# A change to a kernel

A Trainium2 kernel in raw Bass. Each change is traced through the code before it is run; then its result is given, and at the end why.

## The inputs

From the reference program:

~~~python
D_MODEL = 1024
BATCH = 1
SEQ = 256
DEPTH = 2
GRID_W = 64
CTX_LEN = 256
HEAD_DIM = 64
Q_BLOCK = 128
ROPE_BASE = 10000.0
EPS = 1e-6
NEG_INF = -1e30
N_MOD = 9
FFN_RES = 0.5
D_FF = 2816
MLA_HEADS = 8
MLA_Q_RANK = 256
MLA_KV_RANK = 128
MLA_NOPE = 64
MLA_ROPE = 32
MLA_V = 64
GQA_HEADS = 8
GQA_KV_HEADS = 2
SWA_HEADS = 8
SWA_KV_HEADS = 2
WINDOW = 128
NA_HEADS = 8
NA_ROWS = 8
NA_COLS = 16
N_AB = (DEPTH + 1) // 2
N_CD = DEPTH // 2
AB_IN = MLA_Q_RANK + MLA_KV_RANK + MLA_ROPE + (GQA_HEADS + 2 * GQA_KV_HEADS) * HEAD_DIM
AB_OUT = MLA_HEADS * MLA_V + GQA_HEADS * HEAD_DIM
CD_IN = (SWA_HEADS + 2 * SWA_KV_HEADS) * HEAD_DIM + 3 * NA_HEADS * HEAD_DIM
CD_OUT = (SWA_HEADS + NA_HEADS) * HEAD_DIM
kernel_name = 'hybrid_mla_gqa_swa_na_macaron_dit'
_drawn_inputs = setup_inputs
def setup_inputs(seed: int = 0) -> dict:
    key = jax.random.key(seed)
    ks = jax.random.split(key, 24)
    f32 = jnp.float32
    def nrm(k, shape, fan_in, s=1.0):
        return jax.random.normal(k, shape, f32) * (s * fan_in ** -0.5)
    def gain(k, shape):
        return 1.0 + 0.1 * jax.random.normal(k, shape, f32)
    return {
        'x': jax.random.normal(ks[0], (BATCH, SEQ, D_MODEL), f32),
        'c': jax.random.normal(ks[1], (BATCH, D_MODEL), f32),
        'ctx': jax.random.normal(ks[2], (BATCH, CTX_LEN, D_MODEL), f32),
        'c_ctx': jax.random.normal(ks[3], (D_MODEL,), f32),
        'ada_w': nrm(ks[4], (DEPTH, D_MODEL, N_MOD * D_MODEL), D_MODEL, 0.5),
        'ada_b': 0.02 * jax.random.normal(ks[5], (DEPTH, N_MOD * D_MODEL), f32),
        'norm_g': gain(ks[6], (DEPTH, 6, D_MODEL)),
        'ffn_w_gate': nrm(ks[7], (DEPTH, 2, D_MODEL, D_FF), D_MODEL),
        'ffn_w_up': nrm(ks[8], (DEPTH, 2, D_MODEL, D_FF), D_MODEL),
        'ffn_w_down': nrm(ks[9], (DEPTH, 2, D_FF, D_MODEL), D_FF),
        'ab_w_in': nrm(ks[10], (N_AB, D_MODEL, AB_IN), D_MODEL),
        'mla_q_norm': gain(ks[11], (N_AB, MLA_Q_RANK)),
        'mla_w_uq': nrm(ks[12], (N_AB, MLA_Q_RANK, MLA_HEADS * (MLA_NOPE + MLA_ROPE)), MLA_Q_RANK),
        'mla_kv_norm': gain(ks[13], (N_AB, MLA_KV_RANK)),
        'mla_w_ukv': nrm(ks[14], (N_AB, MLA_KV_RANK, MLA_HEADS * (MLA_NOPE + MLA_V)), MLA_KV_RANK),
        'gqa_q_norm': gain(ks[15], (N_AB, HEAD_DIM)),
        'gqa_k_norm': gain(ks[16], (N_AB, HEAD_DIM)),
        'ab_w_out': nrm(ks[17], (N_AB, AB_OUT, D_MODEL), AB_OUT),
        'cd_w_in': nrm(ks[18], (N_CD, D_MODEL, CD_IN), D_MODEL),
        'swa_sink': jax.random.normal(ks[19], (N_CD, SWA_HEADS), f32),
        'na_rpb': 0.1 * jax.random.normal(ks[20], (N_CD, NA_HEADS, 2 * NA_ROWS - 1, 2 * NA_COLS - 1), f32),
        'cd_w_out': nrm(ks[21], (N_CD, CD_OUT, D_MODEL), CD_OUT),
    }
def setup_inputs(seed=0):
    import zlib
    import numpy as np
    out = dict(_drawn_inputs(seed))
    spreads = {}
    factors = {'mla_q_norm': 5.154,
     'gqa_q_norm': 7.663,
     'gqa_k_norm': 5.726,
     'swa_sink': 8.0,
     'na_rpb': 8.0}
    for name, (base, spread) in spreads.items():
        noise = np.random.default_rng([zlib.crc32(name.encode()), seed]).standard_normal(out[name].shape)
        drawn = base * np.exp(spread * noise) if base else spread * noise
        out[name] = jnp.asarray(drawn.astype(out[name].dtype))
    for name, factor in factors.items():
        out[name] = (out[name] * factor).astype(out[name].dtype)
    return out
~~~

## The kernel

This version passes the check below. Parts that the changes do not touch are left out, as marked.

~~~python
import concourse.bass as bass
from concourse import mybir
from contextlib import ExitStack
import numpy as np
F32 = mybir.dt.float32
F32R = mybir.dt.float32r
ALU = mybir.AluOpType
ACT = mybir.ActivationFunctionType
AX_X = mybir.AxisListType.X
P = 128
D = 1024
KD = D // P
LAT = 256
CTX = 256
NT = LAT + CTX
# ... lines 16 to 18 left out
EPS = 1e-6
UW = 2048
UF = UW // KD
GU_STEPS = DFF // UF
DOWN_UNITS = NF * D // UW
ADA_W = 512
ADA_CH = ADA_W // P
ADA_K = 2
ADA_PCS = KD // ADA_K
# ... lines 28 to 34 stand in the diff
QK = 96
MLA_SCALE = float(QK) ** -0.5
HD_SCALE = float(HD) ** -0.5
GRID = 64
NEG = -1e30
C_ADAB, C_NORM, C_C, C_CC, C_QN, C_KVN, C_GQ, C_GK = 0, 144, 240, 248, 256, 258, 259, 260
N_COLS = 264
K_ID, K_ONE, K_KEEP = 0, 128, 256
M_BLK, M_P64, M_P96, M_C64, M_S64, M_C96, M_S96, M_END0 = 0, 128, 256, 384, 640, 896, 1152, 1408
M_SWA, M_NA, M_END1 = 1408, 1920, 1984
def constants():
# ... lines 46 to 49 left out
    blk = np.arange(P) // HD
    m[:, M_BLK:M_BLK + P] = blk[:, None] == blk[None, :]
    for o in range(P):
        first = o % HD < HD // 2
# ... lines 54 to 63 left out
    a64, a32 = angles(HD).T, angles(32).T
# ... lines 65 to 76 left out
class Steps:
# ... lines 78 to 81 left out
    def at(self, *name):
        return self.value[name]
    def did(self, sem, instruction, *name):
        self.next += 1
        assert self.value[name] == self.next, name
        instruction.then_inc(sem, 1)
def mixer_tokens(layer, block):
    tok = []
    tiles = 4 if layer == 0 else 2
    items = [(p, e, t) for p in range(8) for e in range(2) for t in range(tiles)]
    def prep(p):
# ... lines 93 to 112 left out
        else:
            out += [("proj", "dq", p)]
# ... lines 115 to 117 left out
    if layer == 0:
        tok += [("proj", "cq", 0), ("proj", "cq", 1), ("split", 2), ("proj", "ckv", 0), ("proj", "kr", 0),
                ("split", 3), ("rank", "cq", 0), ("rank", "ckv", 0), ("rope", "kr", 0), ("dup", "kr", 0)]
        tok += [("ada", block * ADA_PCS + j) for j in range(ADA_PCS)]
        tok += [("proj", "va", t) for t in range(4)]
        tok += [("flip", block)]
    else:
        tok += [("proj", "ck", 0), ("rope", "ck", 0), ("dup", "ck", 0), ("proj", "cv", 0), ("split", 2)]
        for u in range(2):
            tok += [("proj", "dv", 2 * u), ("proj", "dv", 2 * u + 1), ("split", 3 + u)]
        for u in range(2):
            tok += [("proj", "dk", 2 * u), ("proj", "dk", 2 * u + 1), ("split", 5 + u)]
# ... lines 130 to 133 left out
    pieces = ADA_MIX[layer] * ADA_PCS
    pieces0 = extra = ADA_PCS if layer == 0 else 0
    for i in range(len(items) + 1):
        if i < len(items):
            if i % per_pair == per_pair - 1:
                waiting = prep(i // per_pair + 2) if i // per_pair + 2 < 8 else []
            tok.append(("prob", i))
            if flip is not None:
                tok.append(("flip", flip))
                flip = None
            left = (per_pair - 2 - i) % per_pair + 1
            for _ in range(-(-len(waiting) // left)):
                tok.append(waiting.pop(0))
            while flip is None and extra < min(pieces, pieces0 + -(-(i + 1) * (pieces - pieces0) // (len(items) - 8))):
                tok.append(("ada", block * ADA_PCS + extra))
# ... lines 149 to 151 left out
            if i + 2 < len(items):
                tok.append(("score", i + 2))
            tok.append(("turn", i))
        if i >= 1:
            tok.append(("value", i - 1))
            p, e, t = items[i - 1]
            if e == 1 and t == tiles - 1:
                tok.append(("out", p))
    if flip is not None:
        tok.append(("flip", flip))
    assert extra == pieces
    return tok, items
def pe_steps(t, layer):
    k = t[0]
    if k == "rank":
        return [("sum",) + t[1:]]
    if k == "norm":
        return [("sum",) + t[1:]]
    if k in ("proj", "rope", "score", "turn", "value"):
        return [t]
# ... lines 172 to 177 stand in the diff
        if k == "rank":
            out += [("hi", t[1], c) for c in range(n)]
        return out
    if k == "score":
        return [("exp", t[1])] + ([("sinkexp", t[1])] if layer == 1 and t[1] < 16 else [])
# ... lines 183 to 186 left out
    return []
def dve_steps(t, layer):
    k = t[0]
    if k == "proj":
        return [t]
# ... lines 192 to 197 stand in the diff
        return [("sin",) + t[1:], ("cos",) + t[1:], t]
    if k == "dup":
        return [t]
    if k == "score":
        out = [("bias", t[1])] if layer == 1 else []
# ... lines 203 to 208 stand in the diff
        return out + [("inv", t[1]), ("prob", t[1])]
    if k == "out":
        return [t]
    return []
def dit_kernel(nc, x, c, ctx_x, c_ctx, ada_w, ada_b, norm_g, ffn_w_gate, ffn_w_up, ffn_w_down,
# ... lines 214 to 216 left out
    with es:
        def sb(name, shape, dt=F32):
            return es.enter_context(nc.sbuf_tensor(name, shape, dt))
        def sem(name):
            return es.enter_context(nc.semaphore(name))
        X = sb("X", [P, KD, NT])
# ... lines 223 to 230 left out
        T = [sb(f"T{i}", [P, NT]) for i in range(4)]
        cst = sb("cst", [P, K_KEEP])
        cols = sb("cols", [P, N_COLS])
# ... lines 234 to 240 left out
        rcol = T[3][:, 0:NT // P]
        rinv = T[3][:, NT // P:2 * (NT // P)]
        spare = sb("spare", [P, 1])
        nmax = sb("nmax", [P, DEEP])
        psum_ = sb("psum_", [P, DEEP])
        pinv = sb("pinv", [P, DEEP])
        smax = sb("smax", [P, DEEP])
        sexp = sb("sexp", [P, DEEP])
# ... lines 249 to 260 left out
        with ExitStack() as m0:
            def sm(name, shape, dt=F32):
                return m0.enter_context(nc.sbuf_tensor(name, shape, dt))
            sm("keep0", [P, KD, 2, NT])
            mc0 = sm("mc0", [P, M_END0])
            kdup0 = [sm(f"kdup0{g}", [P, NT]) for g in range(2)]
            va = sm("va", [P, 4, 512])
            vb = sm("vb", [P, 4, P])
            cqn = sm("cqn", [P, 2, 2, NT], F32R)
            ckvn = sm("ckvn", [P, 2, NT], F32R)
            qh0 = [sm(f"qh0{i}", [P, NT]) for i in range(4)]
# ... lines 272 to 277 stand in the diff
                return m1.enter_context(nc.sbuf_tensor(name, shape, dt))
            sm("keep1", [P, KD, 2, NT])
            mc1 = sm("mc1", [P, M_END1])
            toe = sm("toe", [P, 8, 6, GRID])
            kdup1 = [sm(f"kdup1{g}", [P, NT]) for g in range(2)]
            dk = sm("dk", [P, 4, NT])
            dv = sm("dv", [P, 4, 512])
            cv = sm("cv", [P, 4, P])
            qh1 = [sm(f"qh1{i}", [P, LAT]) for i in range(2)]
            p1 = [sm(f"p1{i}", [P, NT]) for i in range(2)]
            pt1 = [sm(f"pt1{i}", [P, 4, P]) for i in range(2)]
        A = sb("A", [P, NF, 2, NT], F32R)
        probs = ([p0, T[2], T[3]], p1 + [T[2]])
        kbuf = {"bk": kh0[0], "ck": T[3]}
        pro_his = [pro_hi, wsp[1][:, :, :].rearrange("p h (k n) -> p (h k) n", n=ADA_W)]
        rows = T[0][:, 0:3 * P].rearrange("p (a b) -> p a b", a=3)
        outs = Ysb[:, 0:4, :].rearrange("p (t a) n -> p t (a n)", t=2)
        ps = [es.enter_context(nc.psum_tensor(f"ps{b}", [P, 512], F32)) for b in range(8)]
        rpb_win = nc.dram_tensor("rpb_win", (8, 7, GRID, 127), F32).ap()
# ... lines 297 to 340 left out
        x_ready = sem("x_ready")
        xd_ready = sem("xd_ready")
        ht_ready = sem("ht_ready")
        hv_ready = sem("hv_ready")
        hh_ready = sem("hh_ready")
# ... lines 346 to 351 stand in the diff
        toe_ready = sem("toe_ready")
        pe_step = sem("pe_step")
        act_step = sem("act_step")
        dve_step = sem("dve_step")
        ot_done = sem("ot_done")
# ... lines 357 to 361 left out
        for l in range(LAYERS):
            for kind in ("ffn0", "mix", "ffn1"):
                phase.append(base)
                base += 2 * GU_STEPS + DOWN_UNITS if kind != "mix" else MIX_IN[l] + 4
        phase.append(base)
# ... lines 367 to 387 left out
        for r in range(1, 6):
            ada_norm[r] = block
            block += 1
            if r % 3 == 1:
                ada_first.append(block)
                block += ADA_MIX[r // 3]
        assert ADA_PRO + block == ADA_ALL
        plans = []
        pe0 = act0 = dve0 = 0
        for l in range(LAYERS):
            toks, items = mixer_tokens(l, ada_first[l])
            pe = Steps([s for t in toks for s in pe_steps(t, l)], pe0)
            ac = Steps([s for t in toks for s in act_steps(t, l)], act0)
            dv_ = Steps([s for t in toks for s in dve_steps(t, l)], dve0)
            plans.append((toks, items, pe, ac, dv_))
            pe0, act0, dve0 = pe.end, ac.end, dv_.end
        unit_end = [
            {0: ("proj", "cq", 1), 1: ("proj", "kr", 0), 2: ("proj", "q", 7), 3: ("proj", "k", 7),
             4: ("proj", "bv", 0), 5: ("proj", "bq", 5), 6: ("proj", "bq", 7)},
            {0: ("proj", "cv", 0), 1: ("proj", "dv", 1), 2: ("proj", "dv", 3), 3: ("proj", "dk", 1),
             4: ("proj", "dk", 3), 5: ("proj", "cq", 1), 6: ("proj", "cq", 3), 7: ("proj", "dq", 5),
             8: ("proj", "dq", 7)},
        ]
        def work_order(l):
            o = []
# ... lines 413 to 418 stand in the diff
                    o.append((t, "dve", ("sin",) + t[1:]))
            return o
        work = [work_order(l) for l in range(LAYERS)]
        B_WORK, B_ADA, B_S, B_PT, B_O = (0, 1), 2, (3, 4, 5), 6, 7
        B_ADA_NORM = 6
        def work_bank(l, name):
            i = [u[0] for u in work[l]].index(name)
            return ps[B_WORK[i % len(B_WORK)]]
# ... lines 427 to 459 left out
        def _(sp):
# ... lines 461 to 469 left out
            for r, g in ((3, gqa_q_norm), (4, gqa_k_norm)):
                for h in range(2):
                    sp.dma_start(rows[r:r + 1, 2, h * HD:(h + 1) * HD], g).then_inc(rows_in, 16)
# ... lines 473 to 484 left out
            def load(n, src, k):
                dst = raw[n % 2][:, 0:src.shape[1] * src.shape[2]].rearrange("p (k n) -> p k n", k=k)
                sp.dma_start(dst, src).then_inc(w_in[n % 2], 16)
# ... lines 488 to 491 left out
            def ffn(n0, l, s):
# ... lines 493 to 495 left out
                if n0 == 0:
# ... lines 497 to 504 left out
                    with sp.Fori(0, ADA_FFN) as i:
                        for j in range(ADA_PCS):
                            sp.wait_ge(ada_mm, ADA_PCS * i + j + 1)
                            kk = ADA_K * ((2 + j) % ADA_PCS)
                            src = ada_cols[0][:, kk:kk + ADA_K, bass.ds((ADA_PRO + (2 + j) // ADA_PCS) * ADA_W + i * ADA_W, ADA_W)]
                            sp.dma_start(ada_raw[:, j % 2, :, :], src).then_inc(ada_in[j % 2], 16)
# ... lines 511 to 533 left out
            for l in range(LAYERS):
                ffn(phase[3 * l], l, 0)
                mc = (mc0, mc1)[l]
# ... lines 537 to 548 left out
                sp.dma_start(mc[:], consts[:, K_KEEP:K_KEEP + mc.shape[1]]).then_inc(mix_in, 16)
                mixer_unit(2)
                mixer_unit(3)
                for t in plans[l][0]:
# ... lines 553 to 562 left out
        def _(pool):
            def residual(b):
                w = NW_POST[b]
                for ch in range(POOL_CH):
                    pool.wait_ge(upd_ready, KD * b + ch + 1)
                    pool.tensor_tensor(X[:, ch, 0:w], X[:, ch, 0:w], Ysb[:, ch, 0:w], ALU.add).then_inc(x_ready, 1)
# ... lines 569 to 572 left out
                    pool.tensor_tensor(H[:, ch, 1, 0:w], h_whole[:, ch, 1, 0:w], H[:, ch, 0, 0:w].bitcast(F32), ALU.subtract).then_inc(hl_ready, 1)
            low(0)
            for h in range(8):
                src = bass.AP(tensor=na_rpb.tensor, offset=na_rpb.offset + h * 465 + 4 * 31 + 15 - 63,
                              ap=[[31, 7], [0, GRID], [1, 127]])
# ... lines 578 to 583 stand in the diff
            low(3)
            residual(3)
            low(4)
            pool.wait_ge(win_in, 16 * 8)
            pool.wait_ge(y_done, 8 * 4)
            for half in range(2):
                for h in range(8):
                    src = bass.AP(tensor=rpb_win.tensor,
                                  offset=rpb_win.offset + h * 7 * GRID * 127 + (1 - half) * GRID * 127 + 63,
                                  ap=[[126, GRID], [GRID * 127, 6], [1, GRID]])
                    pool.dma_start(toe[half * GRID:(half + 1) * GRID, h, :, :], src).then_inc(toe_in, 16)
# ... lines 595 to 597 left out
            for h in range(8):
                pool.tensor_tensor(toe[:, h, :, :], toe[:, h, :, :], mask, ALU.add).then_inc(toe_ready, 1)
# ... lines 600 to 603 left out
        def _(pe):
            mm = nc.tensor.matmul
            def mm3(o, w, v, start, stop):
                mm(o, w[0], v[0], start=start, stop=False)
                mm(o, w[0], v[1], start=False, stop=False)
                return mm(o, w[1], v[0], start=False, stop=stop)
            def hl(t, k, c0, c1):
                return t[:, k, 0, c0:c1], t[:, k, 1, c0:c1]
            def ada_piece(slot, j, bank, split):
                for kk in range(ADA_K):
# ... lines 614 to 616 left out
                    if split:
                        mm(o, sS[:, k, :], ada_hi[:, kk, :], start=start, stop=False)
                        last = mm(o, sS[:, k, :], ada_lo[:, slot, kk, :], start=False, stop=stop)
                    else:
                        last = mm(o, sT[:, k, :], ada_raw[:, slot, kk, :], start=start, stop=stop)
                last.then_inc(ada_mm, 1)
            def ada_fold(bank, ch, row):
                return mm(ps[bank][:, 2 * ch:2 * ch + 2], row, fold[:], start=True, stop=True)
# ... lines 625 to 628 left out
            def sum_sq(ready, used, bank, b, ch, w):
                pe.wait_ge(ready, KD * b + ch + 1)
                for t in range(w // P):
                    last = mm(ps[bank][:, t * SUM_W:(t + 1) * SUM_W], T[ch % 2][:, t * P:(t + 1) * P], ones[:, 0:SUM_W],
                              start=ch == 0 and t == 0, stop=ch == KD - 1, skip_group_check=True)
                last.then_inc(used, 1)
            def spread_inv(n, bank, w):
                pe.wait_ge(diag_ready, n)
                mm(ps[bank][:, 0:w], ones, T[2][:, 0:w], start=True, stop=True).then_inc(spread, 1)
# ... lines 638 to 727 left out
            def mixer(l, b):
                toks, items, st, ac, dv_ = plans[l]
                n0 = phase[b]
                mc = (mc0, mc1)[l]
                qh, kh, pp, pt = (qh0, kh0, probs[0], pt0) if l == 0 else (qh1, None, probs[1], pt1)
# ... lines 733 to 750 left out
                def work_free(name):
                    i = [u[0] for u in work[l]].index(name) - len(B_WORK)
                    if i >= 0:
                        _, eng, reader = work[l][i]
                        pe.wait_ge(act_step if eng == "act" else dve_step, (ac if eng == "act" else dv_).at(*reader))
                first_proj = work[l][0][0]
                for t in toks:
                    k = t[0]
                    if k == "proj":
                        work_free(t)
                        h_waits = t is first_proj
                        o = work_bank(l, t)
# ... lines 763 to 769 left out
                        elif what == "va":
                            W = use(3)
                            pe.wait_ge(dve_step, dv_.at("lo", "ckv", 0))
                            wv = [W[h][:, 0, :].rearrange("p (h e) -> p h e", e=P)[:, :, HD:P] for h in range(2)]
                            last = mm3(o[:, 0:512].rearrange("p (h e) -> p h e", e=HD),
                                       [ckvn[:, h, j * P:(j + 1) * P] for h in range(2)], wv, True, True)
                        elif what == "q":
                            W = use(2)
                            pe.wait_ge(dve_step, dv_.at("lo", "cq", 1))
# ... lines 779 to 781 left out
                        elif what == "k":
                            W = use(3)
                            pe.wait_ge(dve_step, dv_.at("lo", "ckv", 0))
                            last = mm3(o[0:HD, 0:NT], [W[h][:, 0, j * P:j * P + HD] for h in range(2)],
                                       [ckvn[:, h, :] for h in range(2)], True, True)
                        elif what in ("bk", "ck"):
                            last = features(o[:, 0:NT], use(4 if l == 0 else 0), 0, P, NT, h_waits)
                        elif what in ("bv", "cv"):
                            W = use(4 if l == 0 else 0)
                            for tt in range(4):
                                last = by_token(o[:, tt * P:(tt + 1) * P], W, P, P, tt)
                        elif what == "bq":
                            last = features(o[:, 0:NT], use(5 + (j - 4) // 2), (j % 2) * P, P, NT)
                        elif what == "dv":
                            W = use(1 + j // 2)
                            for tt in range(2):
                                last = by_token(o[:, tt * 256:(tt + 1) * 256], W, 0, 256, 2 * (j % 2) + tt)
                        elif what == "dk":
                            last = features(o[:, 0:NT], use(3 + j // 2), (j % 2) * P, P, NT)
                        elif what == "cq":
                            last = features(o[:, 0:LAT], use(5 + j // 2), (j % 2) * P, P, LAT)
                        elif what == "dq":
                            last = features(o[:, 0:LAT], use(7 + (j - 4) // 2), (j % 2) * P, P, LAT)
                        st.did(pe_step, last, *t)
                    elif k in ("rank", "norm"):
# ... lines 807 to 812 stand in the diff
                            last = mm(work_bank(l, name)[:, 0:NT], lw, T[i][:, 0:NT], start=i == 0, stop=i == n - 1)
                        st.did(pe_step, last, *name)
                    elif k == "ada":
                        pe.wait_ge(*ada_landed(t[1]))
                        if t[1] % ADA_PCS == 0:
                            pe.wait_ge(mod_ready, t[1] // ADA_PCS + 1)
# ... lines 819 to 824 left out
                    elif k == "rope":
                        work_free(t)
                        what, j = t[1:]
                        ax = work_bank(l, t)
                        if what == "q":
                            pe.wait_ge(dve_step, dv_.at("proj", "q", j))
                            last = mm(ax[0:QK, 0:LAT], mc[0:QK, M_P96:M_P96 + QK], qh[j % 4][0:QK, 0:LAT], start=True, stop=True)
                        elif what == "kr":
                            pe.wait_ge(dve_step, dv_.at("proj", "kr", 0))
# ... lines 834 to 840 stand in the diff
                        i = t[1]
                        p, e, tt = items[i]
                        if i >= DEEP:
                            pe.wait_ge(act_step, ac.at("exp", i - DEEP))
                        if l == 0 and p < 4:
                            h = 2 * p + e
                            pe.wait_ge(dve_step, max(dv_.at("rope", "q", h), dv_.at("proj", "k", h), dv_.at("dup", "kr", 0)))
                            lhs, rhs = qh[h % 4][0:QK, :], kh[h % 4][0:QK, :]
                        else:
                            g = slice(e * HD, (e + 1) * HD)
                            if l == 0 or p < 4:
                                need = ("rope", "bq" if l == 0 else "cq", p)
                                rhs = kd_[(p % 4) // 2][g, :]
                            else:
                                need = ("proj", "dq", p)
                                rhs = dk[g, p - 4, :]
                            pe.wait_ge(dve_step, dv_.at(*need))
                            lhs = qh[p % 2][g, :]
                        k0_ = 0 if tt < 2 else LAT
                        last = mm(ps[B_S[i % DEEP]][:, k0_:NT], lhs[:, tt * P:(tt + 1) * P], rhs[:, k0_:NT], start=True, stop=True)
                        st.did(pe_step, last, *t)
                    elif k == "turn":
                        i = t[1]
                        tt = items[i][2]
                        pe.wait_ge(dve_step, dv_.at("prob", i))
                        if i == 0:
                            pe.wait_ge(mod_ready, ada_norm[b] + 2)
                        if i >= 1:
                            pe.wait_ge(act_step, ac.at("turn", i - 1))
                        for kt in range(0 if tt < 2 else 2, 4):
                            last = nc.tensor.transpose(ps[B_PT][:, kt * P:(kt + 1) * P], pp[i % DEEP][:, kt * P:(kt + 1) * P], ident)
                        st.did(pe_step, last, *t)
                    elif k == "value":
                        i = t[1]
                        p, e, tt = items[i]
                        pe.wait_ge(act_step, ac.at("turn", i))
                        if e == 0 and tt == 0 and p:
                            pe.wait_ge(dve_step, dv_.at("out", p - 1))
                        if l == 0:
                            v, c0 = (va, (2 * p + e) * HD) if p < 4 else (vb, ((p - 4) // 2) * HD)
                        else:
                            v, c0 = (cv, (p // 2) * HD) if p < 4 else (dv, (2 * (p - 4) + e) * HD)
                        first = 0 if tt < 2 else 2
                        for kt in range(first, 4):
                            last = mm(ps[B_O][e * HD:(e + 1) * HD, tt * P:(tt + 1) * P], v[:, kt, c0:c0 + HD],
                                      pt[i % 2][:, kt, :], start=kt == first, stop=kt == 3)
                        st.did(pe_step, last, *t)
                pe.wait_ge(dve_step, dv_.at("out", 7))
# ... lines 889 to 950 left out
        def _(act):
            A_ = nc.scalar.activation
# ... lines 953 to 960 left out
            def post(b):
                w = NW_POST[b]
                A_(spare[:], epsc[:], ACT.Sqrt)
                for ch in range(KD):
# ... lines 965 to 967 left out
                    A_(T[ch % 2][:, 0:w], Ysb[:, ch, 0:w], ACT.Square).then_inc(sq1_ready, 1)
                act.wait_ge(sq1_used, KD * (b + 1))
                A_(rcol[:, 0:w // P], ps[SS1][:, 0:SUM_W * w // P:SUM_W], ACT.Sqrt, bias=epsc[:, 0:1], scale=1.0 / D).then_inc(root_ready, 1)
            def pre(r):
                w = NW_PRE[r]
                for ch in range(KD):
# ... lines 974 to 979 left out
                    A_(T[ch % 2][:, 0:w], X[:, ch, 0:w], ACT.Square).then_inc(sq2_ready, 1)
                act.wait_ge(sq2_used, KD * (r + 1))
                A_(rcol[:, 0:w // P], ps[SS2][:, 0:SUM_W * w // P:SUM_W], ACT.Sqrt, bias=epsc[:, 0:1], scale=1.0 / D).then_inc(root_ready, 1)
# ... lines 983 to 999 left out
                for ch in range(KD):
                    act.wait_ge(ht_ready, KD * r + ch + 1)
                    for s in range(w // LAT):
                        c_ = slice(s * LAT, (s + 1) * LAT)
                        last = A_(h_whole[:, ch, 1, c_], h_whole[:, ch, 1, c_], ACT.Identity,
                                  bias=mod[:, m0_ + ch, s:s + 1], scale=scol[:, ch, s:s + 1])
# ... lines 1006 to 1016 left out
            def gate_up(q, n0, w):
                def steps(lo_, hi_, with_ada):
                    with act.Fori(lo_, hi_) as i:
                        for j in range(2):
# ... lines 1021 to 1024 left out
                            A_(T[j][:, 0:w], ps[j][:, 0:w], ACT.Silu).then_inc(silu_done, 1)
# ... lines 1026 to 1028 left out
                        for j in range(2):
                            act.wait_ge(prod_done, q * NF + 2 * i + j + 3)
                            copy(A[:, bass.ds(2 * i + j, 1), 0, 0:w].rearrange("p a n -> p (a n)"), T[j][:, 0:w]).then_inc(ahi_done, 1)
# ... lines 1032 to 1053 left out
                    split_hi(n1 + units + 1, y_done, KD * (b + 1))
            def mixer(l, b):
                toks, items, pe, st, dv_ = plans[l]
                n0 = phase[b]
                pp, pt = probs[l], (pt0, pt1)[l]
                for t in toks:
# ... lines 1060 to 1065 stand in the diff
                        for i in range(n):
                            act.wait_ge(dve_step, dv_.at("proj", t[1], i if t[1] == "cq" else t[2]))
                            name = ("square", t[1], t[2], i)
                            st.did(act_step, A_(T[i][:], src[i][:], ACT.Square), *name)
                        act.wait_ge(pe_step, pe.at("sum", t[1], t[2]))
                        d_ = {"cq": 2 * P, "ckv": P}.get(t[1], HD)
                        st.did(act_step, A_(Rm[:], work_bank(l, ("sum", t[1], t[2]))[:, 0:NT], ACT.Sqrt, bias=epsc[:, 0:1], scale=1.0 / d_), "root", *t[1:])
                        if k == "rank":
                            for i in range(n):
                                act.wait_ge(dve_step, dv_.at("scaled", t[1], i))
                                dst = cqn[:, i, 0, :] if t[1] == "cq" else ckvn[:, 0, :]
                                st.did(act_step, copy(dst, src[i][:]), "hi", t[1], i)
                    elif k == "score":
                        i = t[1]
# ... lines 1080 to 1089 stand in the diff
                                                bias=nmax[:, i % DEEP:i % DEEP + 1]), "sinkexp", i)
                    elif k == "ada":
                        if (t[1] + 1) % ADA_PCS == 0:
                            ada_row(t[1] + 1, B_ADA)
                    elif k == "turn":
                        i = t[1]
                        a = 0 if items[i][2] < 2 else 2
                        act.wait_ge(pe_step, pe.at("turn", i))
                        if i >= 2:
                            act.wait_ge(pe_step, pe.at("value", i - 2))
                        st.did(act_step, copy(pt[i % 2][:, a:4, :].rearrange("p a n -> p (a n)"), ps[B_PT][:, a * P:NT]), "turn", i)
                    elif k == "out":
                        p = t[1]
                        w = NW_POST[b]
                        act.wait_ge(pe_step, pe.at("value", (p + 1) * (8 if l == 0 else 4) - 1))
                        st.did(act_step, copy(A[:, p, 0, 0:w], ps[B_O][:, 0:w]), "out", p)
            act.sem_inc(silu_done, 2)
            act.wait_ge(cols_ready, 3)
            for s, c0 in ((0, C_C), (1, C_CC)):
                A_(sT[:, :, s], cols[:, c0:c0 + KD], ACT.Silu).then_inc(s_ready, 1)
# ... lines 1110 to 1112 left out
            A_(spare[:], epsc[:], ACT.Sqrt)
# ... lines 1114 to 1134 left out
        def _(dve):
            TT, STT, TS = nc.vector.tensor_tensor, nc.vector.scalar_tensor_tensor, nc.vector.tensor_scalar
# ... lines 1137 to 1144 left out
            def ada_out(block, bank):
# ... lines 1146 to 1149 left out
                TT(mod[:, m, :], got, bias, ALU.add).then_inc(mod_ready, 1)
# ... lines 1151 to 1160 left out
            def gain(ins):
                gains[0] += 1
                ins.then_inc(gain_ready, 1)
            def post(b, inv):
# ... lines 1165 to 1182 left out
                for ch in range(POOL_CH, KD):
                    TT(X[:, ch, 0:w], X[:, ch, 0:w], Ysb[:, ch, 0:w], ALU.add).then_inc(xd_ready, 1)
            def pre(r, inv):
# ... lines 1186 to 1198 left out
                for ch in range(KD):
                    TT(h_whole[:, ch, 1, 0:w], X[:, ch, 0:w], R[:, 0:w], ALU.mult).then_inc(ht_ready, 1)
# ... lines 1201 to 1209 left out
            def gate_up(q, n0, w, l, s):
                def steps(lo_, hi_, with_ada):
                    with dve.Fori(lo_, hi_) as i:
# ... lines 1213 to 1218 left out
                        for j in range(2):
                            dve.wait_ge(up_done, q * NF + 2 * i + j + 1)
                            dve.wait_ge(silu_done, q * NF + 2 * i + j + 3)
                            TT(T[j][:, 0:w], ps[2 + j][:, 0:w], T[j][:, 0:w], ALU.mult).then_inc(prod_done, 1)
# ... lines 1223 to 1225 left out
                        for j in range(2):
# ... lines 1227 to 1229 left out
                            TT(o, T[j][:, 0:w], hi.bitcast(F32), ALU.subtract).then_inc(alo_done, 1)
# ... lines 1231 to 1250 left out
            def mixer(l, b):
                toks, items, pe, ac, st = plans[l]
                n0 = phase[b]
                mc = (mc0, mc1)[l]
                qh, kh, pp = (qh0, kh0, probs[0]) if l == 0 else (qh1, None, probs[1])
# ... lines 1256 to 1259 left out
                for t in toks:
# ... lines 1261 to 1265 left out
                    elif k == "proj":
                        o = work_bank(l, t)
                        what, j = t[1:]
                        dve.wait_ge(pe_step, pe.at(*t))
                        if what == "q":
                            if j >= 4:
                                dve.wait_ge(pe_step, pe.at("score", (j // 2 - 1) * 8 - 1))
                            last = TS(qh[j % 4][0:QK, :], o[0:QK, :], MLA_SCALE, None, ALU.mult)
                        elif what == "k":
                            if j >= 4:
                                dve.wait_ge(pe_step, pe.at("score", (j // 2 - 1) * 8 - 1))
                            last = nc.vector.tensor_copy(kh[j % 4][0:HD, :], o[0:HD, :])
                        elif (l, what) == (0, "cq"):
                            last = nc.vector.tensor_copy(qh[j][:], o[:])
                        elif what == "ckv":
                            last = nc.vector.tensor_copy(qh[2][:], o[:])
                        elif what == "kr":
                            nc.vector.memset(T[3][0:HD, 0:LAT], 0.0)
                            last = nc.vector.tensor_copy(T[3][HD:QK, :], o[0:32, :])
                        elif what == "va":
                            last = nc.vector.tensor_copy(va[:, j, :], o[:])
                        elif what in ("bk", "ck"):
                            if what == "bk":
                                dve.wait_ge(pe_step, pe.at("score", 8 * 3 - 1))
                            last = nc.vector.tensor_copy(kbuf[what][:], o[:])
                        elif what in ("bv", "cv"):
                            last = nc.vector.tensor_copy((vb if l == 0 else cv)[:, :, :].rearrange("p a n -> p (a n)"), o[:])
                        elif what == "bq":
                            if j == 4 or j == 5:
# ... lines 1295 to 1301 stand in the diff
                                                         o[:].rearrange("p (a n) -> p a n", a=2))
                        elif what == "dk":
                            last = nc.vector.tensor_copy(dk[:, j, :], o[:])
                        else:
                            if j >= 2:
# ... lines 1307 to 1312 stand in the diff
                        dve.wait_ge(act_step, ac.at("root", what, j))
# ... lines 1314 to 1322 stand in the diff
                            for i in range(n):
                                st.did(dve_step, STT(src[i][:], src[i][:], cols[:, g0 + i:g0 + i + 1], Rm[:], ALU.mult, ALU.mult),
                                       "scaled", what, i)
                            for i in range(n):
                                hi, lo_ = (cqn[:, i, 0, :], cqn[:, i, 1, :]) if what == "cq" else (ckvn[:, 0, :], ckvn[:, 1, :])
                                dve.wait_ge(act_step, ac.at("hi", what, i))
                                st.did(dve_step, TT(lo_, src[i][:], hi.bitcast(F32), ALU.subtract), "lo", what, i)
                    elif k == "rope":
                        what, j = t[1:]
                        if what in ("q", "kr"):
                            g, cc, ss = slice(HD, QK), M_C96, M_S96
                            tgt = qh[j % 4] if what == "q" else T[3]
                        else:
                            g, cc, ss = slice(0, P), M_C64, M_S64
                            tgt = kbuf.get(what, qh[j % 2])
                        dve.wait_ge(pe_step, pe.at(*t))
                        st.did(dve_step, TT(T[0][g, 0:LAT], work_bank(l, t)[g, 0:LAT], mc[g, ss:ss + LAT], ALU.mult), "sin", what, j)
                        st.did(dve_step, TT(T[1][g, 0:LAT], tgt[g, 0:LAT], mc[g, cc:cc + LAT], ALU.mult), "cos", what, j)
                        dve.wait_ge(dve_step, st.at("cos", what, j))
                        st.did(dve_step, TT(tgt[g, 0:LAT], T[0][g, 0:LAT], T[1][g, 0:LAT], ALU.add), *t)
                    elif k == "dup":
                        dve.wait_ge(dve_step, st.at("rope", *t[1:]))
                        if t[1] == "kr":
                            for i in range(4):
                                last = nc.vector.tensor_copy(kh[i][HD:QK, :], T[3][HD:QK, :])
                        else:
                            for g in range(2):
                                for half in range(2):
                                    last = nc.vector.tensor_copy(kd_[g][half * HD:(half + 1) * HD, :], kbuf[t[1]][g * HD:(g + 1) * HD, :])
                        st.did(dve_step, last, *t)
                    elif k == "score":
                        i = t[1]
                        p, e, tt = items[i]
                        k0_ = 0 if tt < 2 else LAT
                        S = ps[B_S[i % DEEP]]
                        dve.wait_ge(pe_step, pe.at(*t))
                        if l == 1:
                            if i == 16:
                                dve.wait_ge(toe_ready, 8)
                            bias = mc[:, M_SWA + tt * LAT:M_SWA + (tt + 1) * LAT] if p < 4 else \
                                toe[:, 2 * (p - 4) + e, 2 - 2 * tt + 0:6 - 2 * tt, :].rearrange("p a n -> p (a n)")
                            st.did(dve_step, TT(S[:, 0:LAT], S[:, 0:LAT], bias, ALU.add), "bias", i)
                            dve.wait_ge(dve_step, st.at("bias", i))
# ... lines 1366 to 1372 stand in the diff
                            st.did(dve_step, TS(nmax[:, i % DEEP:i % DEEP + 1], m, sinkc[:, 2 * p + e:2 * p + e + 1], -1.0, ALU.max, ALU.mult),
                                   "sinkmax", i)
                        else:
                            st.did(dve_step, nc.vector.tensor_reduce(nmax[:, i % DEEP:i % DEEP + 1], S[:, k0_:NT], AX_X, ALU.max, negate=True),
                                   "max", i)
                    elif k == "prob":
                        i = t[1]
                        k0_ = 0 if items[i][2] < 2 else LAT
                        tot = psum_[:, i % DEEP:i % DEEP + 1]
                        if l == 1 and i < 16:
                            dve.wait_ge(act_step, ac.at("sinkexp", i))
                            st.did(dve_step, TT(smax[:, i % DEEP:i % DEEP + 1], tot, sexp[:, i % DEEP:i % DEEP + 1], ALU.add), "total", i)
                            dve.wait_ge(dve_step, st.at("total", i))
                            tot = smax[:, i % DEEP:i % DEEP + 1]
                        else:
                            dve.wait_ge(act_step, ac.at("exp", i))
                        st.did(dve_step, nc.vector.reciprocal(pinv[:, i % DEEP:i % DEEP + 1], tot), "inv", i)
                        dve.wait_ge(dve_step, st.at("inv", i))
                        st.did(dve_step, TS(pp[i % DEEP][:, k0_:NT], pp[i % DEEP][:, k0_:NT], pinv[:, i % DEEP:i % DEEP + 1], None, ALU.mult), "prob", i)
                    elif k == "out":
                        p = t[1]
                        w = NW_POST[b]
                        dve.wait_ge(act_step, ac.at("out", p))
                        st.did(dve_step, TT(A[:, p, 1, 0:w], ps[B_O][:, 0:w], A[:, p, 0, 0:w].bitcast(F32), ALU.subtract), "out", p)
            nc.vector.memset(sT[:, :, 2:4], 0.0)
            nc.vector.memset(epsc[:], EPS).then_inc(zero_ready, 1)
            dve.sem_inc(prod_done, 2)
            dve.sem_inc(alo_done, 2)
            for i, (c0, n) in enumerate(((0, P), (P, P), (2 * P, 5))):
# ... lines 1402 to 1408 stand in the diff
            TT(sS[:, :, 2:4], sT[:, :, 0:2], sS[:, :, 0:2].bitcast(F32), ALU.subtract).then_inc(s_split, 1)
            for i, ch in enumerate((3, 4, 5, 6, 7, 0, 1, 2)):
                dve.wait_ge(xt_done, i + 1)
                nc.vector.tensor_copy(X[:, ch, :], ps[ch][:]).then_inc(x_loaded, 1)
            invert(1, NT)
# ... lines 1414 to 1421 left out
            bias = cols[:, 0:n].rearrange("p (a b) -> p a b", b=1).broadcast_to([P, n, 2])
            got = ps[PRO_BANKS[0]][:, 0:2 * n].rearrange("p (a b) -> p a b", b=2)
            TT(mod[:, 0:n, :], got, bias, ALU.add).then_inc(mod_ready, 1)
# ... lines 1425 to 1451 left out
def kernel(**inputs):
# ... lines 1453 to 1458 left out
    for name in _INS:
        a = _np.ascontiguousarray(inputs[name])
        arrays[f"in_{name}"] = a
        args.append(nc.dram_tensor(f"in_{name}", a.shape, _mybir.dt.from_np(a.dtype), kind="ExternalInput").ap())
    k = constants()
    arrays["in_consts"] = k
    args.append(nc.dram_tensor("in_consts", k.shape, _mybir.dt.float32, kind="ExternalInput").ap())
    args.append(nc.dram_tensor("out_0", (1, LAT, D), _mybir.dt.float32, kind="ExternalOutput").ap())
# ... lines 1467 to 1469 left out
~~~

## The check

Each version is built for the chip and then run in the instruction-level simulator with its race detector on. The run must end, and the outputs must be finite and agree with the reference within bounds. A version can fail by a data race, a semaphore race, a deadlock, NaN or inf, wrong values, a read of memory that it has not written, or a refusal by the build. The simulator fills memory that was never written with NaN and refuses most reads of bytes that still belong to an earlier tile.

## Change 1, to the kernel above

~~~diff
--- before.py
+++ after.py
@@ -28,7 +28,7 @@
 ADA_PRO = 4
 ADA_ALL = LAYERS * 9 * D // ADA_W
 ADA_FFN = 7
-ADA_MIX = (14, 6)
+ADA_MIX = (15, 5)
 DEEP = 3
 POOL_CH = 6
 HD = 64
@@ -172,6 +172,8 @@
     return []
 def act_steps(t, layer):
     k = t[0]
+    if k == "norm" and t[1] == "bq":
+        return [("square",) + t[1:] + (0,)]
     if k in ("rank", "norm"):
         n = 2 if t[1] == "cq" else 1
         out = [("square", t[1], t[2], c) for c in range(n)] + [("root",) + t[1:]]
@@ -192,6 +194,8 @@
     if k == "rank":
         n = 2 if t[1] == "cq" else 1
         return [("inv",) + t[1:]] + [("scaled", t[1], c) for c in range(n)] + [("lo", t[1], c) for c in range(n)]
+    if k == "norm" and t[1] == "bq":
+        return [("squares",) + t[1:]]
     if k == "norm":
         return [("inv",) + t[1:], ("normed",) + t[1:]]
     if k == "rope":
@@ -203,6 +207,8 @@
         out += [("max", t[1])]
         if layer == 1 and t[1] < 16:
             out += [("sinkmax", t[1])]
+        if layer == 0 and t[1] >= 32:
+            out += [("scaledmax", t[1])]
         return out
     if k == "prob":
         out = [("total", t[1])] if layer == 1 and t[1] < 16 else []
@@ -272,6 +278,9 @@
             kh0 = [sm(f"kh0{i}", [P, NT]) for i in range(4)]
             p0 = sm("p0", [P, NT])
             Rm = sm("Rm", [P, NT])
+            ssq = sm("ssq", [P, 2, 8])
+            rq = sm("rq", [P, 2, 8])
+            mhalf = sm("mhalf", [P, 8])
             pt0 = [sm(f"pt0{i}", [P, 4, P]) for i in range(2)]
         with ExitStack() as m1:
             def sm(name, shape, dt=F32):
@@ -346,6 +355,8 @@
         hl_ready = sem("hl_ready")
         hd_ready = sem("hd_ready")
         mix_in = sem("mix_in")
+        rq_ready = sem("rq_ready")
+        mhalf_ready = sem("mhalf_ready")
         win_in = sem("win_in")
         toe_in = sem("toe_in")
         sink_in = sem("sink_in")
@@ -413,6 +424,8 @@
             for t in plans[l][0]:
                 if t[0] == "proj":
                     o.append((t, "dve", t))
+                elif t[0] == "norm" and t[1] == "bq":
+                    o.append((("sum",) + t[1:], "dve", ("squares",) + t[1:]))
                 elif t[0] in ("rank", "norm"):
                     o.append((("sum",) + t[1:], "act", ("root",) + t[1:]))
                 elif t[0] == "rope":
@@ -578,6 +591,15 @@
                 pool.dma_start(rpb_win[h], src).then_inc(win_in, 16)
             residual(0)
             low(1)
+            ac, dv_ = plans[0][3], plans[0][4]
+            pool.memset(mhalf[:], -0.5).then_inc(mhalf_ready, 1)
+            for p in range(4, 8):
+                pool.wait_ge(dve_step, dv_.at("squares", "bq", p))
+                if p == 4:
+                    pool.wait_ge(mhalf_ready, 1)
+                if p >= 6:
+                    pool.wait_ge(act_step, ac.at("exp", 8 * (p - 1) - 1))
+                pool.tensor_tensor(rq[:, p % 2, :], ssq[:, p % 2, :], mhalf[:], ALU.pow).then_inc(rq_ready, 1)
             residual(1)
             low(2)
             residual(2)
@@ -807,6 +829,12 @@
                         name = ("sum",) + t[1:]
                         work_free(name)
                         n = 2 if t[1] == "cq" else 1
+                        if t[1] == "bq":
+                            pe.wait_ge(act_step, ac.at("square", t[1], t[2], 0))
+                            for tt in range(4):
+                                last = mm(work_bank(l, name)[:, 2 * tt:2 * tt + 2], T[0][:, tt * P:(tt + 1) * P],
+                                          mc[:, M_BLK:M_BLK + P:HD], start=True, stop=True)
+                            n = 0
                         for i in range(n):
                             pe.wait_ge(act_step, ac.at("square", t[1], t[2], i))
                             lw = ones if k == "rank" else mc[:, M_BLK:M_BLK + P]
@@ -834,7 +862,7 @@
                             last = mm(ax[0:QK, 0:LAT], mc[0:QK, M_P96:M_P96 + QK], T[3][0:QK, 0:LAT], start=True, stop=True)
                         else:
                             src = kbuf.get(what, qh[j % 2])
-                            pe.wait_ge(dve_step, dv_.at("normed", what, j) if what[0] == "b" else dv_.at("proj", what, j))
+                            pe.wait_ge(dve_step, dv_.at("normed", what, j) if what == "bk" else dv_.at("proj", what, j))
                             last = mm(ax[:, 0:LAT], mc[:, M_P64:M_P64 + P], src[:, 0:LAT], start=True, stop=True)
                         st.did(pe_step, last, *t)
                     elif k == "score":
@@ -1060,6 +1088,11 @@
                     k = t[0]
                     if k == "split":
                         split_hi(n0 + t[1], pe_step, pe.at(*unit_end[l][t[1] - 2]))
+                    elif k == "norm" and t[1] == "bq":
+                        act.wait_ge(pe_step, pe.at("proj", "bq", t[2]))
+                        before = [u for u in toks[:toks.index(t)] if u[0] == "rope"][-1]
+                        act.wait_ge(dve_step, dv_.at(*before))
+                        st.did(act_step, A_(T[0][:], work_bank(l, ("proj", "bq", t[2]))[:], ACT.Square), "square", "bq", t[2], 0)
                     elif k in ("rank", "norm"):
                         n = 2 if t[1] == "cq" else 1
                         src = {"cq": [qh0[0], qh0[1]], "ckv": [qh0[2]], "bk": [kbuf["bk"]]}.get(t[1]) or [qh0[t[2] % 2]]
@@ -1080,10 +1113,12 @@
                         p, e, tt = items[i]
                         k0_ = 0 if tt < 2 else LAT
                         sink = l == 1 and i < 16
-                        act.wait_ge(dve_step, dv_.at("sinkmax" if sink else "max", i))
+                        scaled = l == 0 and i >= 32
+                        act.wait_ge(dve_step, dv_.at("sinkmax" if sink else "scaledmax" if scaled else "max", i))
                         if i >= DEEP:
                             act.wait_ge(pe_step, pe.at("turn", i - DEEP))
                         st.did(act_step, A_(pp[i % DEEP][:, k0_:NT], ps[B_S[i % DEEP]][:, k0_:NT], ACT.Exp, bias=nmax[:, i % DEEP:i % DEEP + 1],
+                                            scale=rq[:, p % 2, 2 * tt + e:2 * tt + e + 1] if scaled else 1.0,
                                             accum_out=psum_[:, i % DEEP:i % DEEP + 1]), "exp", i)
                         if sink:
                             st.did(act_step, A_(sexp[:, i % DEEP:i % DEEP + 1], sinkc[:, 2 * p + e:2 * p + e + 1], ACT.Exp,
@@ -1295,7 +1330,8 @@
                                 dve.wait_ge(pe_step, pe.at("score", 8 * 4 - 1) if j == 5 else pe.at("score", 8 * 3 - 1))
                             else:
                                 dve.wait_ge(pe_step, pe.at("score", (j - 1) * 8 - 1))
-                            last = nc.vector.tensor_copy(qh[j % 2][:], o[:])
+                            dve.wait_ge(act_step, ac.at("square", "bq", j, 0))
+                            last = TS(qh[j % 2][:], o[:], cols[:, C_GQ:C_GQ + 1], None, ALU.mult)
                         elif what == "dv":
                             u, half = j // 2, j % 2
                             last = nc.vector.tensor_copy(dv[:, 2 * half:2 * half + 2, u * 256:(u + 1) * 256],
@@ -1307,6 +1343,13 @@
                                 dve.wait_ge(pe_step, pe.at("score", (j - 1) * 4 - 1))
                             last = TS(qh[j % 2][:], o[:, 0:LAT], HD_SCALE, None, ALU.mult)
                         st.did(dve_step, last, *t)
+                    elif k == "norm" and t[1] == "bq":
+                        p = t[2]
+                        dve.wait_ge(pe_step, pe.at("sum", "bq", p))
+                        if p >= 6:
+                            dve.wait_ge(rq_ready, p - 5)
+                        st.did(dve_step, TS(ssq[:, p % 2, :], work_bank(l, ("sum", "bq", p))[:, 0:8], HD * EPS, None, ALU.add),
+                               "squares", "bq", p)
                     elif k in ("rank", "norm"):
                         what, j = t[1:]
                         n = 2 if what == "cq" else 1
@@ -1314,9 +1357,8 @@
                         st.did(dve_step, nc.vector.reciprocal(Rm[:], Rm[:]), "inv", what, j)
                         dve.wait_ge(dve_step, st.at("inv", what, j))
                         if k == "norm":
-                            src = kbuf.get(what, qh[j % 2])
-                            g = cols[:, C_GK:C_GK + 1] if what == "bk" else cols[:, C_GQ:C_GQ + 1]
-                            st.did(dve_step, STT(src[:], src[:], g, Rm[:], ALU.mult, ALU.mult), "normed", what, j)
+                            src = kbuf[what]
+                            st.did(dve_step, STT(src[:], src[:], cols[:, C_GK:C_GK + 1], Rm[:], ALU.mult, ALU.mult), "normed", what, j)
                         else:
                             src = [qh[0], qh[1]] if what == "cq" else [qh[2]]
                             g0 = C_QN if what == "cq" else C_KVN
@@ -1366,7 +1408,15 @@
                         if i >= DEEP:
                             dve.wait_ge(act_step, ac.at("sinkexp" if l == 1 and i - DEEP < 16 else "exp", i - DEEP))
                         sink = l == 1 and i < 16
-                        if sink:
+                        if l == 0 and i >= 32:
+                            m = smax[:, i % DEEP:i % DEEP + 1]
+                            st.did(dve_step, nc.vector.tensor_reduce(m, S[:, k0_:NT], AX_X, ALU.max), "max", i)
+                            dve.wait_ge(dve_step, st.at("max", i))
+                            if i % 8 == 0:
+                                dve.wait_ge(rq_ready, p - 3)
+                            st.did(dve_step, TS(nmax[:, i % DEEP:i % DEEP + 1], m, rq[:, p % 2, 2 * tt + e:2 * tt + e + 1], -1.0, ALU.mult, ALU.mult),
+                                   "scaledmax", i)
+                        elif sink:
                             m = smax[:, i % DEEP:i % DEEP + 1]
                             st.did(dve_step, nc.vector.tensor_reduce(m, S[:, k0_:NT], AX_X, ALU.max), "max", i)
                             dve.wait_ge(dve_step, st.at("max", i))
@@ -1402,7 +1452,6 @@
                 dve.wait_ge(rows_t, i + 1)
                 nc.vector.tensor_copy(cols[:, c0:c0 + n], ps[i][:, 0:n]).then_inc(cols_ready, 1)
             dve.wait_ge(cols_ready, 3)
-            gain(TS(cols[:, C_GQ:C_GQ + 1], cols[:, C_GQ:C_GQ + 1], HD_SCALE, None, ALU.mult))
             dve.wait_ge(consts_in, 16)
             TT(fold[:], ident[0:4, 0:2], ident[0:4, 2:4], ALU.add)
             dve.wait_ge(s_split, 1)
~~~

### Trace

**Step 1. The hunks in order.**
- `ADA_MIX` goes from (14, 6) to (15, 5).
- `act_steps`: a "norm" of "bq" now has one step, `("square","bq",p,0)`; "root" is gone.
- `dve_steps`: a "norm" of "bq" has one step, "squares"; "inv" and "normed" are gone. Layer 0 scores with index 32 and up gain "scaledmax".
- New SBUF tiles `ssq`, `rq` [P,2,8] and `mhalf` [P,8]; new semaphores `rq_ready` and `mhalf_ready`.
- `work_order`: the reader of the bank of ("sum","bq",p) is now DVE "squares".
- Pool: a memset of `mhalf` and four `pow` instructions between `low(1)` and `residual(1)`.
- PE: the bq sum becomes four matmuls into 2-column slices; the rope of bq waits on "proj" instead of "normed".
- ACT: the bq square reads the PSUM bank of the projection into `T[0]`; exp takes `scale=rq[...]`.
- DVE: the bq projection waits for the ACT square and multiplies by the `C_GQ` column; new "squares" and "scaledmax"; the norm's `STT` is left for bk alone; the `gain(TS(...C_GQ...))` is removed.

**Step 2. `ADA_MIX`.** The sum stays 20, so `assert ADA_PRO + block == ADA_ALL` sees the same total. Both `ada_first` and `ada_norm` come from `block`. `mixer_tokens` takes `pieces = ADA_MIX[layer] * ADA_PCS`, 15·4 = 60 for layer 0, and its pacing reaches `pieces` once i+1 is 56. The closing assert `extra == pieces` holds.

**Step 3. Is the arithmetic the same?** Before, q was multiplied by g·HD_SCALE and by 1/sqrt(mean + EPS). Now `ssq` is sum + 64·EPS, and its power -0.5 is 1/(8·sqrt(mean + EPS)), which is HD_SCALE times the reciprocal root. The factor depends on the query token and head, and therefore commutes with rope and with the dot product. The slice `mc[:, M_BLK:M_BLK + P:HD]` takes columns 0 and 64 of the block matrix, one per head, so column 2·tt+e of the sum holds tile tt and head e. `scale=rq[:, p % 2, 2 * tt + e:...]` reads that column. The bias is -max·rq with rq positive, so the exponent is rq·(S - max). Values agree.

**Step 4. The four sum matmuls share a bank.** Each has start=True and stop=True on its own two columns. The PSUM page of the Trainium skill states that such a start clears the written bits of the bank and leaves data alone; nothing accumulates afterwards, so all eight columns survive.

**Step 5. Slots of `ssq` and `rq`.** DVE writes `ssq[p%2]` for p=6 after `rq_ready` ≥ 1, which is the Pool read for p=4; for p=7 the value is 2. Pool overwrites `rq[0]` at p=6 after exp 8·5-1 = 39, the last score of pair 4. Score 32 waits `rq_ready` ≥ 1, score 40 ≥ 2, score 48 ≥ 3 and score 56 ≥ 4. `mhalf` is filled before p=4 through `mhalf_ready`. These counts fit.

**Step 6. `T[0]`.** ACT writes it after the latest preceding rope on DVE. That rope waited for its PE step, which follows the previous bq sum on PE, so the earlier matmul read is past. The next rope writes `T[0]` after `pe.at(*t)`, behind the new sum. Ordered.

**Step 7. The bank of the projection.** ACT reads it first, DVE afterwards through `dve.wait_ge(act_step, ac.at("square", "bq", j, 0))`, and `work_free` waits for DVE's "proj". No two engines meet on it.

**Step 8. Does that wait close a cycle?** The ACT square is issued at the token ("norm","bq",p), while the DVE wait sits at the earlier token ("proj","bq",p). What lies between them? `mixer_tokens` pops prep tokens by `for _ in range(-(-len(waiting) // left))`, and each trip then appends `("score", i + 2)` and `("turn", i)`.

Take pair 6. Scores come eight to a pair in layer 0, so at i=39 `waiting = prep(39 // 8 + 2)` is prep(6), and `left = (8 - 2 - 39) % 8 + 1` is 8. The body of `prep` is left out; the list must hold at least proj, norm and rope of bq 6. With any count from 3 to 8 one token is popped at this trip. At i=40, left is 7, and again one is popped while no more than 7 remain.

With proj first, and the ada and flip tokens left aside, the order is prob 39, proj bq 6, score 41, turn 39, value 38, prob 40, norm bq 6. A different position in the list shifts the trip but leaves a score between the two neighbours.

**Step 9. Following both queues.** DVE handles tokens in order: prob 39, then proj bq 6. There it waits for `act_step` to reach the square of bq 6. Max 41 and scaledmax 41 stand behind it.

ACT handles tokens in order: score 41 comes before norm bq 6. Its exp begins with `act.wait_ge(dve_step, dv_.at("sinkmax" if sink else "scaledmax" if scaled else "max", i))`, so it needs scaledmax 41 from DVE. The square of bq 6 stands behind that exp.

DVE waits for a step behind ACT's wait, and ACT waits for a step behind DVE's wait. Neither can go on; this holds on every schedule, since each engine's queue is in order.

**Step 10. Could the two tokens be adjacent?** That needs two pops in one trip, so more than eight prep tokens for the pair, or the pair placed so. Pair 4, which also brings bk and bv, may have that many. Pairs 5, 6 and 7 bring only bq and perhaps a split. The original wait ran the other way, ACT after DVE's proj, and so was safe with scores between.

**Step 11. Remaining places.** The new tiles add 160 bytes per partition; the total cannot be formed. ACT's scale as a [P,1] fp32 operand is a form the ScalarE page allows. The Trainium skill does not say whether Pool takes `pow`. The removed `gain` lowers both `gains[0]` and `gain_ready`; the waits that use them are in left-out lines.

**Step 12. Weighing.** The cycle of steps 8 and 9 is certain if prep for pairs 5 to 7 holds a handful of tokens, which its printed uses suggest. A build refusal over `pow` would come earlier but has no printed support. The forecast is a deadlock between DVE at a bq projection and ACT at an exp.

Verdict before the run: it deadlocks (chance of passing: 6 in 100).

### Result

The version deadlocked.

~~~text
DeadlockException: Deadlock detected!
simulate(): machine quiescent with 30 timeline(s) still parked — deadlock:
  Core 0: ACT waits for DVE, DVE waits for ACT.
  The program has branches, so an instruction said to be still to come may never run.
  Core 0: ACT is stuck at I-7734 (EventSemaphore, just before kernel.py:1120): dve_step (Sem165) is 159 and must be >= 161. DVE I-9589 (TensorScalarPtr, kernel.py:1334) would add 1, but DVE is stuck at it; 362 more instructions would add to it.
  Core 0: DVE is stuck at I-9589 (TensorScalarPtr, kernel.py:1334): act_step (Sem164) is 71 and must be >= 74. ACT I-7735 (Activation, kernel.py:1120) would add 1, but comes 1 instruction after I-7734, where ACT is stuck; 166 more instructions would add t
~~~

## Trying a fix

Steps 8 and 9 found this cycle: ACT, at `dve_step` 159, needs 161 before its exp; DVE's bq `TS` needs `act_step` 74 against 71. The message's last line is cut. Repair: DVE copies first, ACT squares afterwards, and the bank's release follows that square, restoring the original direction.

~~~diff
--- before.py
+++ after.py
@@ -423,5 +423,7 @@
             o = []
             for t in plans[l][0]:
-                if t[0] == "proj":
+                if t[0] == "proj" and t[1] == "bq":
+                    o.append((t, "act", ("square",) + t[1:] + (0,)))
+                elif t[0] == "proj":
                     o.append((t, "dve", t))
                 elif t[0] == "norm" and t[1] == "bq":
@@ -1090,5 +1092,5 @@
                         split_hi(n0 + t[1], pe_step, pe.at(*unit_end[l][t[1] - 2]))
                     elif k == "norm" and t[1] == "bq":
-                        act.wait_ge(pe_step, pe.at("proj", "bq", t[2]))
+                        act.wait_ge(dve_step, dv_.at("proj", "bq", t[2]))
                         before = [u for u in toks[:toks.index(t)] if u[0] == "rope"][-1]
                         act.wait_ge(dve_step, dv_.at(*before))
@@ -1331,5 +1333,4 @@
                             else:
                                 dve.wait_ge(pe_step, pe.at("score", (j - 1) * 8 - 1))
-                            dve.wait_ge(act_step, ac.at("square", "bq", j, 0))
                             last = TS(qh[j % 2][:], o[:], cols[:, C_GQ:C_GQ + 1], None, ALU.mult)
                         elif what == "dv":
~~~

ACT now waits only for DVE's projection at an earlier token, so the cycle is gone. PE reuses the bank after ACT's square, which follows DVE's read. Two other work units between a bq projection and its norm would deadlock PE, but proj, sum and rope are likely consecutive. The deadlock may have hidden a fault in `pow`, the 15 and 5 split of `ADA_MIX`, or the removed `gain`; none is evident, so a pass is favoured. Chance of passing: 77 in 100.

The patched version passed the check.

The run confirms that the cycle is gone and showed no second fault; the patched version was not run on a chip. The patch cures the fault and keeps the change's aim. It gives up ACT reading the bank ahead of DVE. PE reuses the bank only after ACT's square, as it did before the patch, when that order came through DVE's read. That proj, norm and rope follow each other in `prep` was a guess at left-out lines. Two other work units between a bq projection and its norm would deadlock PE only where ACT, before its square, also waits for a PE step issued at or after the second of them, directly or through DVE; a score or a rope there brings such a wait. The three hunks were tested only together. Issuing the square at ACT's "proj" token is another place to mend; `T[0]` would then have to stay untouched from there until the sum has read it.

## Why change 1 failed

The rule is in the code: each engine takes tokens in list order, and a wait must not name a step that stands behind a wait which needs, directly or through another engine, a step that the waiting engine issues only after its own wait. In the kernel before the change DVE's bq projection had no wait for ACT's square; ACT waited for DVE's "proj" instead. On a chip the same semaphores and in-order queues would hang too.

The trace in hindsight. The forecast was right, and steps 8 and 9 decided it. Their example was pair 6 with scaledmax 41; by the counts the run stops earlier, likely at pair 4 with a plain "max": a scaled score would need `dve_step` 162, not 161. Step 10 had left pair 4 open, saying it "may have that many". The one exp and one turn that fit between `act_step` 71 and the square's 74 point to norm falling a trip after proj there as well. Step 8's range of prep counts and step 10's contents of pairs 5 to 7 rested on left-out lines. The runs settle two doubts of step 11: the build took `pow` on Pool, and the patched version keeps the removal of the `gain`, so its counts do no harm.

To carry over. When a change makes one engine wait for a step that another engine issues at a later token of a shared list, write out what the list puts between the two tokens and check whether the second engine waits there, directly or through another engine, for a step that the first issues only after its new wait.
